# A change to a kernel

A Trainium2 kernel in raw Bass. Each change is traced through the code before it is run; then its result is given, and at the end why.

## The inputs

From the reference program:

~~~python
D_MODEL = 1024
BATCH = 1
SEQ = 256
DEPTH = 2
HEAD_DIM = 64
GRID_W = 64
Q_BLOCK = 128
EPS = 1e-6
NEG_BIG = -1e30
F_MIN = 1e-6
A_HEADS = 6
A_KV_HEADS = 2
ROPE_THETA = 10000.0
B_HEADS = 4
B_KEY_DIM = 64
B_CHUNK = 64
C_HEADS = 6
C_KV_HEADS = 2
C_BRANCHES = ((128, 1), (512, 4), (2048, 16))
D_FF = 2816
CONV_W = 3
A_W = A_HEADS * HEAD_DIM
B_W = B_HEADS * HEAD_DIM
B_K = B_HEADS * B_KEY_DIM
C_W = C_HEADS * HEAD_DIM
MIX_W = A_W + B_W + C_W
SPLITS = (A_W, A_KV_HEADS * HEAD_DIM, A_KV_HEADS * HEAD_DIM,
          B_K, B_K, B_K, B_W, B_W,
          C_W, C_KV_HEADS * HEAD_DIM, C_KV_HEADS * HEAD_DIM)
IN_W = sum(SPLITS)
CONV_CH = 512
CONV_K = 3
FOX_HEADS = 8
FOX_WIDTH = FOX_HEADS * HEAD_DIM
EVEN_IN = 3 * CONV_CH + 3 * FOX_WIDTH + FOX_HEADS
NSA_GROUPS = 4
NSA_HPG = 4
NSA_HEADS = NSA_GROUPS * NSA_HPG
NSA_WIDTH = NSA_HEADS * HEAD_DIM
NSA_KV = NSA_GROUPS * HEAD_DIM
CMP_LEN = 32
CMP_STRIDE = 16
SLC_LEN = 64
SLC_TOPN = 16
WINDOW = 512
SLC_QCHUNK = 16
def setup_inputs(seed=0):
    out = dict(first_inputs(seed))
    for name, value in second_inputs(seed + 1).items():
        if name != "x":
            out[name + "_2"] = value
    return out
def setup_inputs(seed=0):
    import zlib
    import numpy as np
    out = dict(_drawn_inputs(seed))
    spreads = {}
    factors = {'norm_g': 4.089,
     'a_q_norm': 8.0,
     'a_k_norm': 8.0,
     'b_out_norm': 8.0,
     'c_q_norm': 8.0,
     'c_k_norm': 8.0,
     'conv_b': 5.767,
     'ada_b_2': 5.015,
     'norm_g_2': 2.739,
     'even_q_g_2': 56.248,
     'even_k_g_2': 56.525,
     'odd_b_gate_2': 64.0,
     'odd_q_g_2': 47.817,
     'odd_k_g_2': 43.206,
     'odd_cmp_pos_2': 50.295,
     'rel_table_2': 26.28,
     'even_b_f_2': 30.912,
     'odd_cmp_w1_2': 3.312,
     'odd_cmp_w2_2': 2.738,
     'peer_w_q_2': 3.102,
     'peer_keys_2': 3.149,
     'peer_u_2': 3.807,
     'peer_v_2': 3.122}
    for name, (base, spread) in spreads.items():
        noise = np.random.default_rng([zlib.crc32(name.encode()), seed]).standard_normal(out[name].shape)
        drawn = base * np.exp(spread * noise) if base else spread * noise
        out[name] = jnp.asarray(drawn.astype(out[name].dtype))
    for name, factor in factors.items():
        out[name] = (out[name] * factor).astype(out[name].dtype)
    return out
~~~

## The kernel

This version passes the check below. Parts that the changes do not touch are left out, as marked.

~~~python
import math
from contextlib import ExitStack
import numpy as np
import concourse.bass as bass
from concourse import mybir
F32 = mybir.dt.float32
BF16 = mybir.dt.bfloat16
U32 = mybir.dt.uint32
ALU = mybir.AluOpType
ACT = mybir.ActivationFunctionType
AX = mybir.AxisListType
P = 128
D = 1024
T = 256
HD = 64
DC = D // P
TT = T // P
DEPTH = 2
EPS = 1e-6
F_MIN = 1e-6
NEG = -1e30
FF = 2816
FC = FF // P
GRID_W = 64
SCALE = HD ** -0.5
UNIT = 1024
RING = 8
ADA_RING = 4
ADA = 6 * DC
N_CMP, CMP_LEN, CMP_STRIDE = 15, 32, 16
NSA_H, REL_BUCKETS, REL_MAX = 16, 32, 128
PH, NK, TOPK = 8, 128, 16
NDEC, NLEV = 6, 8
# ... lines 34 to 47 left out
NS = sum(n for _, n in SETS)
ND = T - NS
# ... lines 50 to 52 left out
GATES = ND // 4
GPG = GATES // (NG // 2)
def columns():
# ... lines 56 to 69 stand in the diff
    return at, n
COL, N_COL = columns()
CONST = {}
# ... lines 73 to 78 left out
N_ALIBI, N_LM, N_CAUSAL = 6 * 384, 6 * P, 384
def constants():
    out = np.zeros((P, N_CONST), np.float32)
    put = lambda name, v: out[:, CONST[name][0]:CONST[name][1]].__setitem__(slice(None), v)
# ... lines 83 to 95 left out
    row, col = (t // GRID_W).astype(np.float32), (t % GRID_W).astype(np.float32)
# ... lines 97 to 126 left out
    al = -slopes[None, :, None] * np.abs(d)[:, None, :] + logm[:, None, :]
    al = np.where(m[:, None, :] > 0, al, NEG).astype(np.float32)
# ... lines 129 to 144 left out
def lay_out(x):
    A = np.asarray
# ... lines 147 to 152 left out
    dup = lambda v: np.concatenate([v, v])
    lo = lambda v: np.concatenate([v, np.zeros_like(v)])
    hi = lambda v: np.concatenate([np.zeros_like(v), v])
    ch = lambda v: v.reshape(-1, P).T
    for l in range(DEPTH):
        def put(name, v):
            v = v if v.ndim == 2 else v[:, None]
            par[:v.shape[0], COL[name, l]:COL[name, l] + v.shape[1]] = v
        put("ng1", ch(g["norm_g"][l, 0])); put("ng2", ch(g["norm_g"][l, 1]))
        for j in range(3):
# ... lines 163 to 169 stand in the diff
    for l in range(DEPTH):
        par[:, COL["bada", DEPTH + l]:COL["bada", DEPTH + l] + ADA] = ch(g["ada_b_2"][l])
    def put(name, v):
        v = v if v.ndim == 2 else v[:, None]
# ... lines 174 to 184 stand in the diff
    out["params"] = par
    out["consts"] = constants()
# ... lines 187 to 192 left out
    units = []
    for l in range(DEPTH):
        w = g["w_in"][l]
        cut = np.split(w, np.cumsum([384, 128, 128, 256, 256, 256, 256, 256, 384, 128]), 1)
        aq, ak, av, bq, bff, bfb, bi, bg, cq, ck, cv = cut
# ... lines 198 to 215 left out
    units = []
# ... lines 217 to 222 left out
    units = []
# ... lines 224 to 247 left out
    keys = np.zeros((DEPTH, P, 2, NK), f32)
# ... lines 249 to 260 left out
def build(nc, io, out):
    ctx = ExitStack()
    with ctx:
        sb = lambda name, shape, dt=F32: ctx.enter_context(nc.sbuf_tensor(name, shape, dt))
        sems = {}
        def sem(name):
            if name not in sems:
                sems[name] = ctx.enter_context(nc.semaphore(name))
            return sems[name]
# ... lines 270 to 288 left out
        def place(*shape):
            n = int(np.prod(shape))
            v = arena[:, top[0]:top[0] + n]
            top[0] += n
            assert top[0] <= 128 * T, top[0]
            if len(shape) == 1:
                return v
            names = "abcde"[:len(shape)]
            return v.rearrange(f"p ({' '.join(names)}) -> p {' '.join(names)}", **dict(zip(names[1:], shape[1:])))
        const = lambda name: consts[:, CONST[name][0]:CONST[name][1]]
        ident, ones, blk, rot = const("ident"), const("ones"), const("blk"), const("rot")
        cos, sin, iota, half, lvl = const("cos"), const("sin"), const("iota"), const("half"), const("lvl")
        sel8 = const("sel8").rearrange("p (h m) -> p h m", h=8)
        cmask = const("cmask").rearrange("p (t n) -> p t n", t=TT)
        def col(name, l=None, k=0, n=1):
            at = COL[name if l is None else (name, l)] + k
            return params[:, at:at + n]
# ... lines 306 to 309 left out
        alibi = mixc[:, 0:N_ALIBI].rearrange("p (h x) -> p h x", h=6)
# ... lines 311 to 313 left out
        mixT = place(DC, T)
# ... lines 315 to 320 left out
        pr = place(4, 2, T)
        pt = place(2, 2, 2, P)
        oB = place(2, T)
        assert top[0] <= after_levels
# ... lines 325 to 334 stand in the diff
        Cx = place(4, T + 1)
        C2 = place(4, T)
        ATd, ATo = place(4, TT, P), place(4, TT, P)
# ... lines 338 to 349 left out
        top[0] = mixers
# ... lines 351 to 365 stand in the diff
        cbias = place(TT, NSA_H, 16)
# ... lines 367 to 412 left out
        HALF = NK // 2
# ... lines 414 to 421 left out
        lev = [ctx.enter_context(nc.psum_tensor(f"lev{i}", [P, 1024], F32)) for i in range(2)]
# ... lines 423 to 435 stand in the diff
                plan(("norm", o), 1, t)
        for l in range(DEPTH):
            if l == 0:
                plan(("norm", 0), 1)
            plan(("in", l), 7)
            plan(("statA", l), 2)
            plan(("in", l), 2, 7)
# ... lines 443 to 452 stand in the diff
            plan(("down", l), 3)
            plan_halves(2 * l + 2)
        for k in FOX_ORDER:
# ... lines 456 to 462 stand in the diff
            plan(("pq", 0), 1, k)
            if k:
                plan(("ps", 0), 1, k - 1)
        plan(("ps", 0), 5, 3)
        plan(("norm", 6), 1)
        beside = {3: [("kc", 1, 0), ("vc", 2, 0)], 4: [("statK", 1, 0)], 6: [("statN", 4, 0)], 8: [("statN", 2, 4)],
                  10: [("cs", 2, 0)], 9: [("ct", 1, 0)]}
        for k in NSA_ORDER:
# ... lines 471 to 477 stand in the diff
            plan(("pq", 1), 1, k)
            if k:
                plan(("ps", 1), 1, k - 1)
        plan(("ps", 1), 5, 3)
# ... lines 482 to 502 stand in the diff
        def nsa_units():
            us = []
            for c in range(8):
                g2, j = c // 4, c % 4
# ... lines 507 to 513 stand in the diff
                                       first=br == 0, last=br == 1))
            return us
        keys_of = lambda un: un.bias.shape[-1] if un.bias is not None else T
# ... lines 517 to 520 left out
        def scores_read(u):
            if biased[u]:
                return sem("scores_read"), 2 * sum(biased[:u + 1])
            return sem("exp_ready"), 2 * (u + 1)
# ... lines 525 to 542 left out
            def seq(ins, signal=chain, value=None):
                if value is None:
                    n[signal] = n.get(signal, 0) + 1
                    ins.then_inc(sem(signal), 1)
                    eng.wait_ge(sem(signal), n[signal])
                else:
                    ins.then_inc(signal, 1)
                    eng.wait_ge(signal, value)
# ... lines 551 to 627 left out
        def _(pe):
            state = {"unit": -1, "pending": 0, "held": 0}
            def mm(o, lhsT, rhs, start=True, stop=True, signal=None, **kw):
                ins = nc.tensor.matmul(o, lhsT, rhs, start=start, stop=stop, **kw)
                if signal is not None:
                    ins.then_inc(signal, 1)
                elif state["pending"]:
                    ins.then_inc(sem("units_used"), 1)
                    state["pending"] -= 1
# ... lines 637 to 646 left out
            def open_job(*j):
                if job[j] >= 4:
                    pe.wait_ge(freed(*j)[0], freed(*j)[1] - 1)
                return bank_of(*j)
# ... lines 651 to 705 left out
            def stat(name, l, n, ready, value, src=sq):
                pe.wait_ge(sem(ready), value)
                for i in range(n):
                    b = open_job(name, l, i)
                    mm(b[:, :], blk, src[:, 2 * i:2 * i + 2], signal=filled(name, l, i)[0])
            def start_tiles():
# ... lines 712 to 719 left out
                for c, i in steps:
# ... lines 721 to 723 left out
                    ins = nc.tensor.matmul(b[i // 2][:, i % 2 * T:(i % 2 + 1) * T], ring[:, i, c], hT[:, c],
                                           start=False, stop=True, skip_group_check=True)
                    if c == DC - 1:
                        ins.then_inc(filled("in", 0, i // 2)[0] if i % 2 else sem("units_used"), 2 if i in (2, 4, 6) else 1)
                state["unit"] = RING - 1
            def level(l, k):
                g = l * NLEV + k
# ... lines 731 to 737 stand in the diff
                    pe.wait_ge(sem("queries_decayed"), l * NDEC + at + 1)
                kk, qq = (fk, qB) if k == 5 else (ek[:, at % 2], eq[:, at % 2])
                side = slice(0, HD) if k == 6 else slice(HD, P) if k == 7 else slice(0, P)
                out_ = lev[g % 2][:, :].rearrange("p (h t q) -> p h t q", h=4, t=TT)
                for h in range(4):
                    for t in range(TT):
                        s = 1 - t if k == 0 else t
                        mm(out_[:, h, t], kk[side, h, s * P:(s + 1) * P], qq[side, h, t * P:(t + 1) * P],
                           signal=sem("lev_filled") if h == 3 and t == 1 else None)
            def attention(name, us, u0, beside={}):
                n, jobs = len(us), 0
                for step in range(n + 4):
                    if step in beside:
                        beside[step]()
                    if step < n:
                        u, un = u0 + step, us[step]
# ... lines 754 to 792 stand in the diff
                if l == 0:
# ... lines 794 to 803 left out
                for k in range(4, 11):
# ... lines 805 to 819 left out
                    if k == 8:
                        stat("statC", l, 2, "sqC", l + 1)
                        pe.wait_ge(sem("normA"), l + 1)
                        for i in range(2):
                            b = open_job("rot", l, i)
                            mm(b[:, :], rot, rawA[:, 2 * i:2 * i + 2], signal=filled("rot", l, i)[0])
                for k in (6, 7):
# ... lines 827 to 844 stand in the diff
                for k in range(3):
                    b = open_job("out", l, k)
# ... lines 847 to 1007 left out
            first_tiles(("fin", FOX_ORDER[0]), 4)
# ... lines 1009 to 1012 left out
                    tile_nat(b, 1, filled("fin", k)[0])
                elif k == 12:
                    tile_T(b, 0, hT, filled("fin", k)[0])
                else:
                    tile_T(b, 0, hT, None)
                    tile_T(b, 1, hT, filled("fin", k)[0])
# ... lines 1019 to 1023 left out
            pe.wait_ge(sem("qkF"), 1)
# ... lines 1025 to 1091 left out
                    tile_nat(b, 1, filled("nin", k)[0])
                elif k == 10:
                    tile_nat(b, 0, filled("nin", k)[0])
                else:
                    tile_T(b, 0, hT, None, first=k == 0, h0=48)
                    tile_T(b, 1, hT, filled("nin", k)[0])
# ... lines 1098 to 1109 left out
            pe.wait_ge(sem("kN_ready"), 1)
# ... lines 1111 to 1122 left out
        def _(act):
            seq = counter(act, "act_chain")
            A = nc.scalar.activation
            def wait(*sv):
                act.wait_ge(*sv)
            def norm(o):
                A(tiny[:, :], epsc[:, :], ACT.Sqrt).then_inc(sem("act_free"), 1)
# ... lines 1130 to 1159 left out
                wait(*freed("half", o, 0))
# ... lines 1161 to 1167 left out
                        square(3, half_of(1), "sq_ready")
                root(1, half_of(1))
# ... lines 1170 to 1175 stand in the diff
            def roots(dst, name, l, n):
                for i in range(n):
                    wait(*filled(name, l, i))
                    A(dst[:, 2 * i:2 * i + 2], bank_of(name, l, i)[:, :].rearrange("p (a t) -> p a t", a=2), ACT.Sqrt,
                      bias=epsc[:, :], scale=1.0 / HD).then_inc(freed(name, l, i)[0], 1)
            def decay(l, k):
                m = P >> k
                wait(sem("diffs"), l * NDEC + k + 1)
                if k >= 2:
                    wait(sem("lev_filled"), l * NLEV + k - 1)
                if k == NDEC - 1:
                    for dst, c in ((eq, 8), (ek, 9)):
                        A(dst[:, k % 2], dl[:, k % 2], ACT.Exp, scale=lvl[:, c:c + 1]).then_inc(sem("decays"), 2)
# ... lines 1189 to 1196 left out
            def attention(name, us, u0, beside={}):
# ... lines 1198 to 1200 left out
                for un in us:
# ... lines 1202 to 1204 left out
                    else:
                        mids += 1
                        ends.append((sem("pv_mid"), mids))
                for step in range(n + 3):
                    if step in beside:
                        beside[step]()
                    if step < n:
# ... lines 1212 to 1219 stand in the diff
                                A(pr[:, u % 4, hh, 0:nk], sc[:, u % 2, hh, 0:nk], ACT.Exp, bias=nmax[:, u % 4, hh:hh + 1], scale=-1.0,
                                  accum_out=sums[:, u % 4, hh:hh + 1]).then_inc(sem("exp_ready"), 1)
                            else:
                                A(pr[:, u % 4, hh, 0:nk], S(u)[:, hh, 0:nk], ACT.Exp, bias=nmax[:, u % 4, hh:hh + 1],
                                  accum_out=sums[:, u % 4, hh:hh + 1]).then_inc(sem("exp_ready"), 1)
# ... lines 1225 to 1234 stand in the diff
                    A(sP[:, k // 4, 2 * (k % 4):2 * (k % 4) + 2], bank_of("ps", p, k)[:, :]
                      .rearrange("p (h s k) -> p h s k", h=2, s=2), ACT.Copy).then_inc(freed("ps", p, k)[0], 1)
# ... lines 1237 to 1252 left out
                for k in range(2):
                    A(staged[:, 512 * k:512 * (k + 1)], lev[0][0:NS, 512 * k:512 * (k + 1)], ACT.Copy).then_inc(sem("xn_staged"), 1)
# ... lines 1255 to 1285 left out
                        A(chT[:, 0, at], src[:, 0, of], ACT.Copy, scale=-1.0).then_inc(sem("act_free"), 1)
# ... lines 1287 to 1315 left out
            for l in range(DEPTH):
# ... lines 1317 to 1320 left out
                for k in range(2):
                    wait(sem("fx_ready"), 2 * l + k + 1)
                    A(fk[:, 2 * k:2 * k + 2], fk[:, 2 * k:2 * k + 2], ACT.Exp).then_inc(sem("f_exp"), 1)
# ... lines 1324 to 1326 left out
                A(C2, fk, ACT.Ln).then_inc(sem("logf"), 1)
                for k in (2, 3) if l else ():
                    drain(qB[:, 2 * k - 4:2 * k - 2], "in", l, k)
                for k in range(4, 11):
                    if l == 0 and k == 10:
                        decay(l, 5)
                    if k < 6:
                        drain(rawA[:, 2 * (k - 4):2 * (k - 4) + 2], "in", l, k)
                    elif k < 8:
# ... lines 1336 to 1357 stand in the diff
                            .then_inc(freed("in", l, k)[0], 1)
                    if l and k < 10:
                        decay(l, k - 4)
                    if k == 5:
                        wait(*freed("in", l, 5))
                        A(sq[:, 0:4], rawA, ACT.Square).then_inc(sem("sqA"), 1)
                    if k == 6:
                        roots(rsq, "statA", l, 2)
                    if k == 7:
                        wait(*freed("in", l, 7))
                        A(sq[:, 0:4], rawC, ACT.Square).then_inc(sem("sqC"), 1)
# ... lines 1369 to 1373 left out
                def outputs_B():
                    wait(*filled("ob", l, 0))
                    ob = bank_of("ob", l, 0)[:, :].rearrange("p (a t) -> p a t", a=2)
                    seq(A(oB, ob, ACT.Copy))
                    A(sq[:, 0:2], ob, ACT.Square).then_inc(sem("sqB"), 1)
                    wait(sem("sqB"), l + 1)
                    act.sem_inc(freed("ob", l, 0)[0], 1)
                def finish_B():
                    A(rsq[:, 0:2], bank_of("statB", l, 0)[:, :].rearrange("p (a t) -> p a t", a=2), ACT.Sqrt,
                      bias=epsc[:, :], scale=1.0 / HD).then_inc(freed("statB", l, 0)[0], 1)
                def prepare_B():
                    wait(*filled("statB", l, 0))
                    A(tiny[:, :], epsc[:, :], ACT.Sqrt).then_inc(sem("act_free"), 1)
# ... lines 1387 to 1392 left out
                for k in range(FC):
# ... lines 1394 to 1397 left out
                    for hh in range(2):
                        n = hh * FC + k
                        A(cv[:, g % 4, hh], bank_of("up", l, k)[:, hh * T:(hh + 1) * T], ACT.Identity,
                          bias=col("cb", l, n), scale=col("cw1", l, n)).then_inc(sem("conv_mid"), 1)
# ... lines 1402 to 1409 left out
                wait(sem("z_ready"), gp - 1)
# ... lines 1411 to 1420 stand in the diff
                if k not in (4, 5, 12):
                    wait(*filled("fin", k))
                if k < 2:
                    A(cbT[:, 2 * k:2 * k + 2], pair(b), ACT.Copy).then_inc(freed("fin", k)[0], 1)
                elif k < 4:
                    A(prod[:, 2 * k - 4:2 * k - 2], pair(b), ACT.Copy).then_inc(freed("fin", k)[0], 1)
                elif 6 <= k < 10:
                    A(rawF[:, 2 * k - 12:2 * k - 10], pair(b), ACT.Copy).then_inc(freed("fin", k)[0], 1)
                    if k == 9:
                        wait(*freed("fin", 9))
                        A(sq, rawF, ACT.Square).then_inc(sem("sqF"), 1)
                elif k == 12:
                    wait(sem("f_abs"), 1)
                    A(lsig, lsig, ACT.Exp, scale=-1.0).then_inc(sem("f_e"), 1)
# ... lines 1435 to 1443 stand in the diff
                        A(rsF[:, 2 * i:2 * i + 2], pair(bank_of("statF", i)), ACT.Sqrt, bias=epsc[:, :], scale=1.0 / HD)\
# ... lines 1445 to 1451 left out
            for t in range(TT):
                last = bias[:, :, P * (TT - 1 - t) + CMP_LEN - 1:T:CMP_STRIDE]
                A(cbias[:, t, :, 0:last.shape[-1]], last, ACT.Copy).then_inc(sem("cbias_ready"), 1)
            for k in NSA_ORDER:
                if k == "w1":
# ... lines 1457 to 1464 left out
                    for c in range(2):
                        A(hidrep[:, c, :, 0:N_CMP], hid[:, 1, c].unsqueeze(1).broadcast_to([P, 8, N_CMP]), ACT.Copy)\
                            .then_inc(sem("hidrep_ready") if c else sem("act_free"), 1)
# ... lines 1468 to 1476 left out
                wait(*filled("nin", k))
                if k < 2:
                    A(kvc[:, k, 0], b[:, 0:T].rearrange("p (n s) -> p s n", s=CMP_STRIDE), ACT.Copy).then_inc(sem("act_free"), 1)
                    A(kvc[:, k, 1], b[:, T:2 * T].rearrange("p (n s) -> p s n", s=CMP_STRIDE), ACT.Copy).then_inc(freed("nin", k)[0], 1)
                elif k < 6:
                    A(rawQ[:, 2 * k - 4:2 * k - 2], pair(b), ACT.Copy).then_inc(freed("nin", k)[0], 1)
# ... lines 1483 to 1490 stand in the diff
                    A(kcn, kb, ACT.Copy).then_inc(sem("kcn_ready"), 1)
                    seq(A(kcsq, kb, ACT.Square), *freed("kc", 0))
                    act.sem_inc(sem("kcsq_ready"), 1)
                    for c in range(2):
                        wait(*filled("vc", c))
                        A(vrep[:, c], bank_of("vc", c)[:, 0:P], ACT.Copy).then_inc(freed("vc", c)[0], 1)
                elif k == 4:
                    wait(*filled("statK", 0))
                    A(kcrs, bank_of("statK", 0)[:, 0:2 * N_CMP].rearrange("p (c n) -> p c n", c=2), ACT.Sqrt, bias=epsc[:, :],
                      scale=1.0 / HD).then_inc(freed("statK", 0)[0], 1)
                elif k == 5:
                    wait(*freed("nin", 5))
                    A(sq, rawQ, ACT.Square).then_inc(sem("sqN"), 1)
# ... lines 1504 to 1508 left out
                elif k == 7:
                    wait(*freed("nin", 7))
                    A(sq[:, 0:4], rawK.rearrange("p a c t -> p (a c) t"), ACT.Square).then_inc(sem("sqN"), 1)
# ... lines 1512 to 1568 left out
        def _(dve):
            V = nc.vector
            seq = counter(dve, "dve_chain")
            def wait(*sv):
                dve.wait_ge(*sv)
# ... lines 1574 to 1651 left out
                        wait(sem("scores_filled"), u + 1)
# ... lines 1653 to 1696 left out
            for c in range(DC):
# ... lines 1698 to 1702 left out
                if c == 0:
                    wait(*freed("norm", 0, 0))
# ... lines 1705 to 1712 stand in the diff
                    wait(sem("consts_in"), 16)
# ... lines 1714 to 1740 left out
                    seq(V.scalar_tensor_tensor(out=rawA[:, 0:3], in0=rawA[:, 0:3], scalar=col("aq", l), in1=rsq[:, 0:3],
                                               op0=ALU.mult, op1=ALU.mult))
                    seq(V.scalar_tensor_tensor(out=rawA[:, 3], in0=rawA[:, 3], scalar=col("ak", l), in1=rsq[:, 3],
                                               op0=ALU.mult, op1=ALU.mult), "normA")
                def roots_C(k):
                    wait(*freed("statC", l, 1))
                    seq(V.reciprocal(rsq[:, k], rsq[:, k]))
# ... lines 1748 to 1756 stand in the diff
                    wait(*filled("rot", l, i))
                    x2, r2 = rawA[:, 2 * i:2 * i + 2], ropec[:, 2 * i:2 * i + 2]
# ... lines 1759 to 1770 stand in the diff
                    if step < NDEC:
# ... lines 1772 to 1778 left out
                    if step >= 2:
# ... lines 1780 to 1782 left out
                        src = lev[g % 2][:, :].rearrange("p (h t q) -> p h t q", h=4, t=TT)
                        if k < 2:
                            seq(V.tensor_copy((ATo, ATd)[k], src), "lev_freed")
# ... lines 1786 to 1789 left out
                    if 0 <= step - 1 < NDEC:
# ... lines 1791 to 1794 left out
                        V.tensor_tensor(ek[:, k % 2], ek[:, k % 2], fk, ALU.mult).then_inc(sem("keys_decayed"), 1)
# ... lines 1796 to 1802 left out
                    seq(V.scalar_tensor_tensor(out=oB, in0=oB, scalar=col("bo", l), in1=rsq[:, 0:2], op0=ALU.mult, op1=ALU.mult))
# ... lines 1804 to 1811 left out
                for k in range(FC):
# ... lines 1813 to 1815 left out
                    for hh in range(2):
# ... lines 1817 to 1821 left out
                        fin = V.scalar_tensor_tensor(out=c[:, 0:T - 1], in0=u[:, 1:T], scalar=col("cw2", l, n),
# ... lines 1823 to 1825 left out
                        else:
                            seq(fin)
                    do_ada(ADA_TURNS[l][1 + k])
# ... lines 1829 to 1840 stand in the diff
                picks[0] += 1
# ... lines 1842 to 1927 left out
            def experts(p):
# ... lines 1929 to 1983 left out
                def weigh(step):
                    n = 2 * p * GATES + step
                    half, q = step // GATES, step % GATES
                    dst = acts[:, half * HALF:(half + 1) * HALF, 4 * q:4 * q + 4]
# ... lines 1988 to 2010 left out
            seq(V.memset(cum, 0.0))
            for i, (t0, n) in enumerate(SETS):
# ... lines 2013 to 2019 stand in the diff
            seq(V.tensor_scalar(cum[R8], bank_of("fin", 12)[R8, 0:T], col("bf")[R8], None, ALU.add), *freed("fin", 12))
            seq(V.scalar_tensor_tensor(out=lsig, in0=cum, scalar=-1.0, in1=cum, op0=ALU.mult, op1=ALU.max), "f_abs")
# ... lines 2022 to 2025 left out
            seq(V.tensor_tensor(lsig[R8], cum[R8], lsig[R8], ALU.subtract))
            seq(V.tensor_tensor_scan(cum[R8], lsig[R8], fzero[R8], 0.0, ALU.add, ALU.add))
# ... lines 2028 to 2034 stand in the diff
                x = prod[:, 2 * i:2 * i + 2]
                seq(V.tensor_tensor(x, x, pair(bank_of("fin", 4 + i)), ALU.mult), *freed("fin", 4 + i))
            fcw = lambda j, c: col("fcw", None, 4 * j + c)
# ... lines 2038 to 2042 left out
            wait(*freed("fin", 1))
            seq(V.tensor_tensor(mixT[:, 0:4], cmid, cbT, ALU.mult), "conv_out")
            wait(*freed("fin", 11))
            dve.sem_inc(sem("vF_ready"), 1)
# ... lines 2047 to 2053 stand in the diff
            seq(V.memset(hidrep, 0.0), "nsa_zero")
            norm(6)
# ... lines 2056 to 2071 left out
            wait(*freed("statN", 3))
            seq(V.reciprocal(rsQ, rsQ))
# ... lines 2074 to 2081 stand in the diff
                    *(freed("nin", 10) if t else ()))
            seq(V.tensor_scalar(gates, gates, -80.0, -1.0, ALU.max, ALU.mult), "g_pre")
# ... lines 2084 to 2123 left out
~~~

## The check

Each version is built for the chip and then run in the instruction-level simulator with its race detector on. The run must end, and the outputs must be finite and agree with the reference within bounds. A version can fail by a data race, a semaphore race, a deadlock, NaN or inf, wrong values, a read of memory that it has not written, or a refusal by the build. The simulator fills memory that was never written with NaN and refuses most reads of bytes that still belong to an earlier tile.

## Change 1, to the kernel above

~~~diff
--- before.py
+++ after.py
@@ -56,14 +56,14 @@
     at, n = {}, 0
     for l in range(DEPTH):
         for name, k in (("ng1", DC), ("ng2", DC), ("cw0", 2 * FC), ("cw1", 2 * FC), ("cw2", 2 * FC), ("cb", 2 * FC),
-                        ("aq", 1), ("ak", 1), ("cq", 1), ("ck_lo", 1), ("ck_hi", 1), ("bo", 1), ("lb", 4)):
+                        ("aq", 1), ("ak", 1), ("cq", 1), ("ck", 1), ("bo", 1), ("lb", 4)):
             at[name, l] = n
             n += k
     for l in range(2 * DEPTH):
         at["bada", l] = n
         n += ADA
-    for name, k in (("png", 4 * DC), ("fcw", 12), ("fq", 1), ("fk_lo", 1), ("fk_hi", 1), ("bf", 1),
-                    ("nq", 1), ("nkc_lo", 1), ("nkc_hi", 1), ("nks_lo", 1), ("nks_hi", 1), ("nkw_lo", 1), ("nkw_hi", 1),
+    for name, k in (("png", 4 * DC), ("fcw", 12), ("fq", 1), ("fk", 1), ("bf", 1),
+                    ("nq", 1), ("nkc_lo", 1), ("nkc_hi", 1), ("nks", 1), ("nkw", 1),
                     ("bgate", 48), ("pos", 2 * CMP_LEN)):
         at[name] = n
         n += k
@@ -163,7 +163,7 @@
             put(f"cw{j}", ch(g["conv_w"][l, j]))
         put("cb", ch(g["conv_b"][l]))
         put("aq", dup(g["a_q_norm"][l])); put("ak", dup(g["a_k_norm"][l]))
-        put("cq", dup(g["c_q_norm"][l])); put("ck_lo", lo(g["c_k_norm"][l])); put("ck_hi", hi(g["c_k_norm"][l]))
+        put("cq", dup(g["c_q_norm"][l])); put("ck", dup(g["c_k_norm"][l]))
         put("bo", dup(g["b_out_norm"][l]))
         put("lb", np.concatenate([g["b_lb"][0, l].reshape(4, HD).T, g["b_lb"][1, l].reshape(4, HD).T], 0))
         put("bada", ch(g["b_ada"][l]))
@@ -174,11 +174,11 @@
         par[:v.shape[0], COL[name]:COL[name] + v.shape[1]] = v
     put("png", ch(g["norm_g_2"].reshape(-1)))
     put("fcw", np.concatenate([ch(g["even_conv_w_2"][0, j]) for j in range(3)], 1))
-    put("fq", dup(g["even_q_g_2"][0])); put("fk_lo", lo(g["even_k_g_2"][0])); put("fk_hi", hi(g["even_k_g_2"][0]))
+    put("fq", dup(g["even_q_g_2"][0])); put("fk", dup(g["even_k_g_2"][0]))
     put("bf", g["even_b_f_2"][0])
     put("nq", dup(g["odd_q_g_2"][0]))
-    for i, n in enumerate(("nkc", "nks", "nkw")):
-        put(n + "_lo", lo(g["odd_k_g_2"][0, i])); put(n + "_hi", hi(g["odd_k_g_2"][0, i]))
+    put("nkc_lo", lo(g["odd_k_g_2"][0, 0])); put("nkc_hi", hi(g["odd_k_g_2"][0, 0]))
+    put("nks", dup(g["odd_k_g_2"][0, 1])); put("nkw", dup(g["odd_k_g_2"][0, 2]))
     put("bgate", np.broadcast_to(g["odd_b_gate_2"][0], (P, 48)))
     pos = g["odd_cmp_pos_2"][0]
     put("pos", np.concatenate([dup(pos[0].T), dup(pos[1].T)], 1))
@@ -325,10 +325,9 @@
         top[0] = after_levels
         mixers = top[0]
         rawA, rawC = place(4, T), place(4, T)
-        vA, vC = place(TT, 2, P), place(TT, 2, P)
-        kzA, kzC = place(2, T), place(2, T)
+        vAC = place(2, TT, P)
         rsq = place(4, T)
-        vB = place(TT, 4, P)
+        vB = place(TT, 2, P)
         fk = place(4, T)
         qB = place(4, T)
         gB = place(2, T)
@@ -351,15 +350,13 @@
         cbT, prod, cmid = place(4, T), place(4, T), place(4, T)
         rawF = place(8, T)
         rsF = place(8, T)
-        kzF = place(4, 2, T)
-        vF = place(4, TT, 2, P)
+        vF = place(4, TT, P)
         cum, lsig, fzero = place(T), place(T), place(T)
         top[0] = mixers
         rawQ, rsQ = place(8, T), place(8, T)
         kvc = place(2, 3, CMP_STRIDE, T // CMP_STRIDE)
         rawK = place(2, 2, T)
-        kzN = place(2, 2, 2, T)
-        vN = place(2, 2, TT, 2, P)
+        vN = place(2, 2, TT, P)
         Vc = place(2, 4, P)
         top[0] = 0
         bias = place(NSA_H, T)
@@ -423,13 +420,20 @@
         four = ctx.enter_context(nc.psum_tensor("banks", [P, 2048], F32))
         banks = [four[:, 512 * i:512 * (i + 1)] for i in range(4)]
         gate_banks = [[lev[k][:, :] for k in range(2)], [four[:, 1024 * k:1024 * (k + 1)] for k in range(2)]]
-        S = lambda u: lev[0][:, 512 * (u % 2):512 * (u % 2) + 512].rearrange("p (h k) -> p h k", h=2)
-        PTb = lambda u: lev[1][:, 512 * (u % 2):512 * (u % 2) + 512].rearrange("p (h c q) -> p h c q", h=2, c=2)
+        S = lambda u: lev[u % 2][:, :].rearrange("p (h k) -> p h k", h=2)[:, :, 0:T]
         job = {}
         NATT = 12
         def plan(name, n, first=0):
             for i in range(first, first + n):
                 job[name + (i,)] = len(job)
+        def plan_attention(name, n, units=1, beside={}):
+            for step in range(n + 4):
+                for other in beside.get(step, ()):
+                    plan(other, 1)
+                if 0 <= step - 3 < n:
+                    plan(("pt", *name), 1, step - 3)
+                if 0 <= step - 4 < n and (step - 4) % units == 0:
+                    plan(name, 1, (step - 4) // units)
         def plan_halves(o):
             for t in range(TT):
                 plan(("half", o), 1, t)
@@ -443,10 +447,7 @@
             plan(("statC", l), 2)
             plan(("rot", l), 2)
             plan(("in", l), 2, 9)
-            plan(("ob", l), 1)
-            plan(("att", l), 8)
-            plan(("statB", l), 1)
-            plan(("att", l), NATT - 8, 8)
+            plan_attention(("att", l), NATT, 1, {2: [("ob", l)], NATT: [("statB", l)]})
             plan(("out", l), 3)
             plan_halves(2 * l + 1)
             plan(("up", l), FC)
@@ -456,7 +457,7 @@
             plan(("fin",), 1, k)
             if k == 0:
                 plan(("statF",), 4)
-        plan(("attF",), 8)
+        plan_attention(("attF",), 8)
         plan(("foxout",), 3)
         plan_halves(5)
         for k in range(4):
@@ -471,7 +472,7 @@
             plan(("cmp",) if k == "w1" else ("nin",), 2 if k == "w1" else 1, 0 if k == "w1" else k)
             for name, n, first in beside.get(k, ()):
                 plan((name,), n, first)
-        plan(("attN",), 16)
+        plan_attention(("attN",), 32, 2)
         plan(("nsaout",), 3)
         plan_halves(7)
         for k in range(4):
@@ -482,21 +483,22 @@
         bank_of = lambda *j: banks[job[j] % 4]
         filled = lambda *j: (sem(f"filled{job[j] % 4}"), job[j] // 4 + 1)
         freed = lambda *j: (sem(f"freed{job[j] % 4}"), job[j] // 4 + 1)
+        PTb = lambda *j: bank_of("pt", *j)[:, :].rearrange("p (h c q) -> p h c q", h=2, c=2)
         class Unit:
-            def __init__(self, q, kz, v, bias, out, gate=None, forget=None, pre=None, first=True, last=True):
-                self.q, self.kz, self.v, self.bias, self.out = q, kz, v, bias, out
+            def __init__(self, q, keys, v, bias, out, gate=None, forget=None, pre=None, first=True, last=True):
+                self.q, self.keys, self.v, self.bias, self.out = q, keys, v, bias, out
                 self.gate, self.forget, self.pre, self.first, self.last = gate, forget, pre, first, last
         window = lambda t: slice(P - P * t, P - P * t + T)
         def units_of(l):
             us = []
-            for q, kz, v, al, o in ((rawA, kzA, vA, None, 0), (rawC, kzC, vC, alibi, 5)):
+            for q, v, al, o in ((rawA, vAC[:, 0], None, 0), (rawC, vAC[:, 1], alibi, 5)):
                 for p in range(3):
                     for t in range(TT):
                         b = None if al is None else al[:, p::3, window(t)]
-                        us.append(Unit(q[:, p, t * P:(t + 1) * P], kz, v, b, mixT[:, o + p, t * P:(t + 1) * P]))
+                        us.append(Unit(q[:, p, t * P:(t + 1) * P], q[:, 3], v, b, mixT[:, o + p, t * P:(t + 1) * P]))
             return us
         def fox_units():
-            return [Unit(rawF[:, c, t * P:(t + 1) * P], kzF[:, c], vF[:, c],
+            return [Unit(rawF[:, c, t * P:(t + 1) * P], rawF[:, 4 + c], vF[:, c],
                          causal[:, P - P * t:2 * P].unsqueeze(1).broadcast_to([P, 2, P * (t + 1)]),
                          mixT[:, 4 + c, t * P:(t + 1) * P], forget=(2 * c, 2 * c + 1))
                     for c in range(4) for t in range(TT)]
@@ -507,7 +509,7 @@
                 for t in range(TT):
                     for br in range(2):
                         at = (8 * g2 + j) * 3 + 1 + br
-                        us.append(Unit(rawQ[:, c, t * P:(t + 1) * P], kzN[:, br, g2], vN[:, br, g2],
+                        us.append(Unit(rawQ[:, c, t * P:(t + 1) * P], rawK[:, br, g2], vN[:, br, g2],
                                        bias[:, 2 * c:2 * c + 2, :] if t else bias[:, 2 * c:2 * c + 2, P:T],
                                        mixT[:, c, t * P:(t + 1) * P], gate=gates[:, t, at:at + 13:12],
                                        pre=(Vc[:, g2, j], pcT[:, t, g2]) if br == 0 else None,
@@ -731,7 +733,7 @@
                 if g >= 2:
                     pe.wait_ge(sem("lev_freed"), g - 1)
                 if l > 0 and k < 2:
-                    pe.wait_ge(sem("pt_ready"), l * NATT)
+                    pe.wait_ge(*scores_read(l * NATT - 1))
                 at = min(k, NDEC - 1)
                 if k != 5:
                     pe.wait_ge(sem("keys_decayed"), l * NDEC + at + 1)
@@ -754,39 +756,41 @@
                         nk = keys_of(un)
                         if u >= 2:
                             pe.wait_ge(*scores_read(u - 2))
+                        f = un.forget is not None
                         for hh in range(2):
-                            f = un.forget is not None
-                            mm(S(u)[:, hh, 0:nk], un.q, un.kz[:, hh, 0:nk], stop=not f,
+                            side = slice(hh * HD, (hh + 1) * HD)
+                            mm(S(u)[:, hh, 0:nk], un.q[side], un.keys[side, 0:nk], stop=not f,
                                signal=sem("scores_filled") if hh and not f else None)
-                            if f:
-                                mm(S(u)[:, hh, 0:nk], sel8[:, un.forget[hh]], cum[:, 0:nk], start=False,
-                                   signal=sem("scores_filled") if hh else None)
+                        for hh in range(2 if f else 0):
+                            mm(S(u)[:, hh, 0:nk], sel8[:, un.forget[hh]], cum[:, 0:nk], start=False,
+                               signal=sem("scores_filled") if hh else None)
                     if 0 <= step - 3 < n:
                         u, un = u0 + step - 3, us[step - 3]
                         nc_ = keys_of(un) // P
                         pe.wait_ge(sem("probs_ready"), 2 * (u + 1))
-                        if u >= 2:
-                            pe.wait_ge(sem("pt_ready"), u - 1)
+                        j = ("pt", *name, step - 3)
+                        open_job(*j)
                         for hh in range(2):
                             for c in range(nc_):
-                                ins = nc.tensor.transpose(PTb(u)[:, hh, c], pr[:, u % 4, hh, c * P:(c + 1) * P], ident)
+                                ins = nc.tensor.transpose(PTb(*name, step - 3)[:, hh, c], pr[:, u % 4, hh, c * P:(c + 1) * P], ident)
                                 if hh and c == nc_ - 1:
-                                    ins.then_inc(sem("pt_filled"), 1)
+                                    ins.then_inc(filled(*j)[0], 1)
                     if 0 <= step - 4 < n:
                         u, un = u0 + step - 4, us[step - 4]
                         nc_ = keys_of(un) // P
-                        pe.wait_ge(sem("pt_ready"), u + 1)
+                        pe.wait_ge(*freed("pt", *name, step - 4))
                         if un.first:
                             j = (*name, jobs)
                             jobs += 1
                             ob = open_job(*j)
                         if un.pre is not None:
                             mm(ob[:, 0:P], un.pre[0], un.pre[1], True, False)
-                        for hh in range(2):
-                            for c in range(nc_):
+                        for c in range(nc_):
+                            for hh in range(2):
+                                side = slice(hh * HD, (hh + 1) * HD)
                                 end = hh and c == nc_ - 1
-                                mm(ob[:, 0:P], un.v[:, c, hh], pt[:, u % 2, hh, c],
-                                   un.first and un.pre is None and hh + c == 0, bool(end) and un.last,
+                                mm(ob[side, 0:P], un.v[:, c, side], pt[:, u % 2, hh, c],
+                                   un.first and un.pre is None and c == 0, c == nc_ - 1 and un.last,
                                    None if not end else filled(*j)[0] if un.last else sem("pv_mid"))
             pe.wait_ge(sem("ones_in"), 16)
             for l in range(DEPTH):
@@ -827,18 +831,18 @@
                     level(l, k)
                 pe.wait_ge(sem("lev_freed"), NLEV * (l + 1) - 1)
                 pe.wait_ge(sem("qkA"), l + 1)
-                pe.wait_ge(sem("vz_ready"), l + 1)
+                pe.wait_ge(*freed("in", l, 9))
                 def outputs_B():
-                    pe.wait_ge(sem("lev_freed"), NLEV * (l + 1))
                     b = open_job("ob", l, 0)
                     for cc in range(2):
                         for t in range(TT):
-                            for i, (h, s, at) in enumerate([(2 * cc + k, t if dd else 1 - t, ATd if dd else ATo)
-                                                            for k in range(2) for dd in range(2)]):
-                                mm(b[:, cc * T + t * P:cc * T + (t + 1) * P], vB[:, s, h], at[:, h, t], i == 0, i == 3,
-                                   filled("ob", l, 0)[0] if cc and t and i == 3 else None)
+                            for dd, (s, at) in enumerate(((1 - t, ATo), (t, ATd))):
+                                for k in range(2):
+                                    side = slice(k * HD, (k + 1) * HD)
+                                    mm(b[side, cc * T + t * P:cc * T + (t + 1) * P], vB[:, s, cc, side], at[:, 2 * cc + k, t],
+                                       dd == 0, dd == 1, filled("ob", l, 0)[0] if cc and t and dd and k else None)
                 attention(("att", l), units_of(l), l * NATT,
-                          {2: outputs_B, NATT: lambda: stat("statB", l, 1, "sqB", l + 1),
+                          {1: lambda: pe.wait_ge(sem("lev_freed"), NLEV * (l + 1)), 2: outputs_B, NATT: lambda: stat("statB", l, 1, "sqB", l + 1),
                            6: lambda: pe.wait_ge(sem("qkC"), l + 1)})
                 mixed = {c: [freed("att", l, 2 * (c if c < 3 else c - 2) + t) for t in range(TT)] for c in (0, 1, 2, 5, 6, 7)}
                 mixed[3] = [(sem("mixB"), l + 1)]
@@ -1170,6 +1174,8 @@
                 for c in range(DC):
                     wait(sem("h_scaled"), 8 * o + c + 1)
                     shift(c, half_of(1), "h_ready")
+            def values(v, b, signal):
+                A(v, b[:, :].rearrange("p (i t c) -> p i t c", i=2, t=TT), ACT.Copy).then_inc(signal, 1)
             def drain(dst, *j):
                 wait(*filled(*j))
                 A(dst, bank_of(*j)[:, :], ACT.Copy).then_inc(freed(*j)[0], 1)
@@ -1212,8 +1218,8 @@
                         u, nk = u0 + step, keys_of(us[step])
                         if not biased[u]:
                             wait(sem("max_ready"), u + 1 - sum(biased[:u]))
-                        if u >= 4:
-                            wait(sem("pt_filled"), u - 3)
+                        if step >= 4:
+                            wait(*filled("pt", *name, step - 4))
                         for hh in range(2):
                             if biased[u]:
                                 wait(sem("scores_read"), 2 * sum(biased[:u]) + hh + 1)
@@ -1225,10 +1231,11 @@
                     if 0 <= step - 3 < n:
                         u = u0 + step - 3
                         nc_ = keys_of(us[step - 3]) // P
-                        wait(sem("pt_filled"), u + 1)
+                        wait(*filled("pt", *name, step - 3))
                         if step - 3 >= 2:
                             wait(*ends[step - 5])
-                        A(pt[:, u % 2, :, 0:nc_], PTb(u)[:, :, 0:nc_], ACT.Copy).then_inc(sem("pt_ready"), 1)
+                        A(pt[:, u % 2, :, 0:nc_], PTb(*name, step - 3)[:, :, 0:nc_], ACT.Copy)\
+                            .then_inc(freed("pt", *name, step - 3)[0], 1)
             def experts(p):
                 def scores(k):
                     wait(*filled("ps", p, k))
@@ -1336,22 +1343,10 @@
                         drain(rawC[:, 2 * (k - 6):2 * (k - 6) + 2], "in", l, k)
                     elif k == 8:
                         wait(*filled("in", l, k))
-                        b = bank_of("in", l, k)
-                        for i, v in enumerate((vA, vC)):
-                            for hh in range(2):
-                                src = b[:, i * T:(i + 1) * T].rearrange("p (t c) -> p t c", t=TT)[:, :, hh * HD:(hh + 1) * HD]
-                                ins = A(v[:, :, hh, hh * HD:(hh + 1) * HD], src, ACT.Copy)
-                                last = i == 1 and hh == 1
-                                ins.then_inc(freed("in", l, k)[0] if last else sem("act_free"), 1)
+                        values(vAC, bank_of("in", l, k), freed("in", l, k)[0])
                     elif k == 9:
                         wait(*filled("in", l, k))
-                        b = bank_of("in", l, k)
-                        for i in range(2):
-                            for hh in range(2):
-                                src = b[:, i * T:(i + 1) * T].rearrange("p (t c) -> p t c", t=TT)[:, :, hh * HD:(hh + 1) * HD]
-                                ins = A(vB[:, :, 2 * i + hh, hh * HD:(hh + 1) * HD], src, ACT.Copy)
-                                last = i == 1 and hh == 1
-                                ins.then_inc(freed("in", l, k)[0] if last else sem("vz_ready") if i == 1 and hh == 0 else sem("act_free"), 1)
+                        values(vB.rearrange("p t i c -> p i t c"), bank_of("in", l, k), freed("in", l, k)[0])
                     else:
                         wait(*filled("in", l, k))
                         A(gB, bank_of("in", l, k)[:, :].rearrange("p (a t) -> p a t", a=2), ACT.Copy)\
@@ -1411,10 +1406,6 @@
                 A(sa[:, gp % 2], cv[:, gp % 4, 0], ACT.Silu).then_inc(sem("a_silu"), 1)
             def pair(b):
                 return b[:, :].rearrange("p (a t) -> p a t", a=2)
-            def values(v, b, i, signal):
-                for hh in range(2):
-                    src = b[:, i * T:(i + 1) * T].rearrange("p (t c) -> p t c", t=TT)[:, :, hh * HD:(hh + 1) * HD]
-                    A(v[:, :, hh, hh * HD:(hh + 1) * HD], src, ACT.Copy).then_inc(signal if hh and signal else sem("act_free"), 1)
             norm(4)
             for k in FOX_ORDER:
                 b = bank_of("fin", k)
@@ -1435,9 +1426,7 @@
                     wait(sem("f_e1"), 1)
                     A(lsig, lsig, ACT.Ln).then_inc(sem("f_ln"), 1)
                 elif k >= 10:
-                    wait(sem("vF_zero"), 1)
-                    values(vF[:, 2 * k - 20], b, 0, None)
-                    values(vF[:, 2 * k - 19], b, 1, freed("fin", k)[0])
+                    values(vF[:, 2 * k - 20:2 * k - 18], b, freed("fin", k)[0])
                 if k == 0:
                     for i in range(4):
                         wait(*filled("statF", i))
@@ -1483,8 +1472,7 @@
                 elif k < 8:
                     A(rawK[:, k - 6], pair(b), ACT.Copy).then_inc(freed("nin", k)[0], 1)
                 else:
-                    values(vN[:, k - 8, 0], b, 0, None)
-                    values(vN[:, k - 8, 1], b, 1, freed("nin", k)[0])
+                    values(vN[:, k - 8], b, freed("nin", k)[0])
                 if k == 3:
                     wait(*filled("kc", 0))
                     kb = bank_of("kc", 0)[:, 0:2 * N_CMP].rearrange("p (c n) -> p c n", c=2)
@@ -1705,8 +1693,7 @@
                     seq(V.reciprocal(rstd[:, :], std[:, :]), "rstd_first")
             for l in range(DEPTH):
                 def clear():
-                    for z in (vA, vC, vB, Cx[:, :, 0:1]):
-                        seq(V.memset(z, 0.0))
+                    seq(V.memset(Cx[:, :, 0:1], 0.0))
                 if l:
                     clear()
                 if l == 0:
@@ -1748,9 +1735,7 @@
                 def norm_C():
                     seq(V.scalar_tensor_tensor(out=rawC[:, 0:3], in0=rawC[:, 0:3], scalar=col("cq", l), in1=rsq[:, 0:3],
                                                op0=ALU.mult, op1=ALU.mult))
-                    seq(V.scalar_tensor_tensor(out=kzC[:, 0], in0=rawC[:, 3], scalar=col("ck_lo", l), in1=rsq[:, 3],
-                                               op0=ALU.mult, op1=ALU.mult))
-                    seq(V.scalar_tensor_tensor(out=kzC[:, 1], in0=rawC[:, 3], scalar=col("ck_hi", l), in1=rsq[:, 3],
+                    seq(V.scalar_tensor_tensor(out=rawC[:, 3], in0=rawC[:, 3], scalar=col("ck", l), in1=rsq[:, 3],
                                                op0=ALU.mult, op1=ALU.mult), "qkC")
                 def rotary_A(i):
                     bc = lambda v: v.unsqueeze(1).broadcast_to([P, 2, T])
@@ -1759,12 +1744,8 @@
                     seq(V.tensor_tensor(r2, bank_of("rot", l, i)[:, :].rearrange("p (a t) -> p a t", a=2), bc(sin), ALU.mult),
                         freed("rot", l, i)[0], freed("rot", l, i)[1])
                     wait(sem("cos_done"), 2 * l + i + 1)
-                    seq(V.tensor_tensor(x2, x2, r2, ALU.add))
-                def keys_A():
-                    rotary_A(1)
-                    seq(V.tensor_scalar(kzA[:, 0], rawA[:, 3], half[:, 0:1], None, ALU.mult))
-                    seq(V.tensor_scalar(kzA[:, 1], rawA[:, 3], half[:, 1:2], None, ALU.mult), "qkA")
-                turn = lambda: (rotary_A(0), keys_A())
+                    seq(V.tensor_tensor(x2, x2, r2, ALU.add), *(("qkA",) if i else ()))
+                turn = lambda: (rotary_A(0), rotary_A(1))
                 beside = {3: norm_A, 7: turn} if l else {7: lambda: roots_C(3)}
                 before = {} if l else {2: norm_A, 4: turn}
                 for step in range(NLEV + 2):
@@ -1829,12 +1810,8 @@
                 if l == 0:
                     mods(0, 5, 6)
                 residual(2 * l + 2, ("down", l), l, 5, ADA_TURNS[l][1 + FC:], lambda: mods(l + 1, 0, 6))
-            def k_norms(dst, raw, rs, lo, hi):
-                for hh, g in enumerate((lo, hi)):
-                    last = V.scalar_tensor_tensor(out=dst[:, :, hh], in0=raw, scalar=g, in1=rs, op0=ALU.mult, op1=ALU.mult)
-                    if hh == 0:
-                        seq(last)
-                return last
+            def normed(raw, rs, gain):
+                return V.scalar_tensor_tensor(out=raw, in0=raw, scalar=gain, in1=rs, op0=ALU.mult, op1=ALU.mult)
             picks = [0]
             def pick(ins, behind=1):
                 ins.then_inc(sem("pick_chain"), 1)
@@ -2013,7 +1990,6 @@
                 seq(V.tensor_reduce(folds[:, t0:t0 + n], ident.rearrange("p (s n) -> p n s", n=n), AX.X, ALU.add))
             for i, at in enumerate((const("first"), iota[:, 0:TOPK])):
                 seq(V.tensor_copy(steps[:, i], at.unsqueeze(2).broadcast_to([P, TOPK, HB])))
-            seq(V.memset(vF, 0.0), "vF_zero")
             pair = lambda b: b[:, :].rearrange("p (a t) -> p a t", a=2)
             wait(*filled("fin", 12))
             R8 = slice(0, 8)
@@ -2028,7 +2004,7 @@
             wait(*freed("statF", 3))
             seq(V.reciprocal(rsF, rsF))
             seq(V.scalar_tensor_tensor(out=rawF[:, 0:4], in0=rawF[:, 0:4], scalar=col("fq"), in1=rsF[:, 0:4], op0=ALU.mult, op1=ALU.mult))
-            seq(k_norms(kzF, rawF[:, 4:8], rsF[:, 4:8], col("fk_lo"), col("fk_hi")), "qkF")
+            seq(normed(rawF[:, 4:8], rsF[:, 4:8], col("fk")), "qkF")
             for i in range(2):
                 wait(*freed("fin", 2 + i))
                 wait(*filled("fin", 4 + i))
@@ -2047,7 +2023,6 @@
             attention(("attF",), fox_units(), F0)
             residual(5, ("foxout",), 2, 2, (6, 5, 5, 0), lambda: mods(3, 0, 6))
             experts(0)
-            seq(V.memset(vN, 0.0))
             seq(V.memset(kvc[:, :, 2], 0.0))
             seq(V.memset(cbias, NEG))
             seq(V.memset(pcs, 0.0))
@@ -2074,8 +2049,8 @@
             seq(V.scalar_tensor_tensor(out=rawQ, in0=rawQ, scalar=col("nq"), in1=rsQ, op0=ALU.mult, op1=ALU.mult), "q_ready")
             wait(*freed("statN", 5))
             seq(V.reciprocal(rsQ[:, 0:4], rsQ[:, 0:4]))
-            seq(k_norms(kzN[:, 0], rawK[:, 0], rsQ[:, 0:2], col("nks_lo"), col("nks_hi")))
-            seq(k_norms(kzN[:, 1], rawK[:, 1], rsQ[:, 2:4], col("nkw_lo"), col("nkw_hi")), "kN_ready")
+            seq(normed(rawK[:, 0], rsQ[:, 0:2], col("nks")))
+            seq(normed(rawK[:, 1], rsQ[:, 2:4], col("nkw")), "kN_ready")
             wait(*filled("nin", 10))
             for t in range(TT):
                 seq(V.tensor_tensor(gates[:, t], bank_of("nin", 10)[:, t * P:t * P + 48], col("bgate", None, 0, 48), ALU.add),
~~~

### Trace

1. The hunks in order:
   - `columns` and `lay_out`: lo/hi key gains become dup'd `ck`, `fk`, `nks`, `nkw`. `nkc_lo/hi` stay.
   - Arena: `kzA/kzC/kzF/kzN` go. `vAC`, `vB`, `vF`, `vN` lose their zero halves.
   - PSUM: `S(u)` takes all of `lev[u % 2]`, one head per bank. `PTb` moves into the four-bank ring, with `plan_attention` numbering the jobs.
   - Units read raw keys.
   - `level`: `pt_ready` becomes `scores_read`.
   - PE attention: scores by row half, PV by column half, `pt_filled`/`pt_ready` become `filled`/`freed`.
   - `outputs_B`: column halves, with its `lev_freed` wait moved to step 1.
   - ACT: one copy per value bank.
   - DVE: value memsets and masked keys go, norms run in place.

2. Gains. `kz[hh]` was the key tile with the other 64 rows zeroed. Now `un.q[side]` meets `un.keys[side]` over the same 64 rows. `dup` fills both halves, so each head sees its former product. `keys` is `rawA[:, 3]`, `rawC[:, 3]`, `rawF[:, 4 + c]` or `rawK[:, br, g2]`, each of width T. The printed code gives `nkc_lo/hi` both a column and a value.

3. Do the row halves conflict in PSUM? Rows 0-63 and 64-127 form different row tiles, and the Trainium skill's PSUM page says different row tiles must not access one bank together. `lev[u % 2]` viewed as (h, 512) puts head 0 in its first bank and head 1 in its second, so the two writes miss each other. The fox `sel8` matmul uses all rows, is issued after both halves and adds to a bank opened with `start=True`. Nothing else clears that bank in between.

4. Who last held `lev`? `u0` is 0 or 12 for the layers, so unit `u0` takes `lev[0]`, last written by level 6. PE waits `lev_freed >= NLEV * (l + 1) - 1`, which covers level 6. Unit `u0+1` takes `lev[1]`, level 7's buffer, and the new step 1 entry waits `NLEV * (l + 1)` before the scores are issued, since `beside[step]()` comes first. In layer 1, levels 0 and 1 wait `scores_read(11)`. Unit 11 is biased, so the value is 2*6 = 12 and follows the reads of unit 10 too.

5. Job order in layer attention. `plan_attention` gives, per step, the beside job, then pt, then att. Step 2: ob. Step 3: pt0. Step 4: pt1, att0. Step 5: pt2, att1. PE runs `beside[step]()`, then `open_job` for pt, then for att, in the same order. Step 12 gives statB, pt9, att8 in both. Step 15 gives att11 only. The keys agree: `("pt", "att", l, i)` both times.

6. Does the shorter ring lock up? The usual case is att(k) opening at step k+4 and needing att(k-2) freed. PE has then issued scores up to k+4, so an evacuation of unit k-2 by DVE step k+4 suffices. Its PV was issued two steps before. For pt(k) the predecessor is pt(k-2), freed by ACT after `ends` for unit k-4, whose PV is already issued. This closes for any evacuation lag of at most six steps. The DVE attention loop is left out.

7. The side jobs. pt2 at PE step 5 is four jobs after ob, so it needs ob freed. ACT does that in `outputs_B` after `sqB`, which must come by ACT step 5. Near the end the jobs run att7, statB, pt9, att8, pt10, att9, so att9 at PE step 13 needs statB freed. ACT's `finish_B` must come before it needs pt11, that is by its step 14. PE fills statB at the head of step 12. The table of ACT steps is left out, so this stays open as the tightest point. Nothing printed places either call too late.

8. NSA with `units=2`: pt0; pt1, att0; pt2; pt3, att1; pt4. `un.first` is true at even units only, matching `(step - 4) % 2 == 0`; 32 units give 16 jobs. pt4 at step 7 needs att0, whose second unit's PV was at step 5. pt6 at step 9 needs att1, closed at step 7. The same six-step lag suffices.

9. Counts per bank. Each pt job gives one `filled` increment, on the last transpose, and one `freed`, on the ACT copy. A later job in that bank opens only after this `freed`, so increments by ACT and DVE on one `freed` semaphore stay ordered. ACT's guard on `pr[:, u % 4]` waits `filled` for pt step-4, which is the previous holder. For steps 0 to 3, ACT's previous loop already waited for every pt of its attention.

10. PV accumulation. `ob[side, 0:P]` with `un.v[:, c, side]` has K = 128, 64 columns, output start partition 0 or 64. At c = 0 each half clears only its own two quadrants, since the skill's zero region is bank × quadrants written. c = 1 then adds. With `pre`, the full 128-partition matmul clears first and both halves add; the window unit has `first=False` and adds as well. The signal sits on hh = 1 of the last c, the last issued, and matmuls complete in program order.

11. `outputs_B`: per (cc, t) the order is dd0 k0, dd0 k1, dd1 k0, dd1 k1. Each half starts and then adds with no other start in its quadrants between. Does `vB[:, s, cc, side]` match the old `vB[:, s, 2cc + k]`? The copy's i index is the 128-column group, so yes. The signal needs cc, t, dd and k all 1, which is the final matmul.

12. Value copies. A bank of 512 splits as i 2, t 2, c 128, and `vAC`, the rearranged `vB`, two slices of `vF`, and `vN[:, k - 8]` all have shape [2, 2, 128]. All bytes PV reads are written, so the lost memsets leave no NaN. PE's wait is `freed("in", l, 9)`, carried by the vB copy. The vAC copy precedes it on ACT, a strict FIFO queue per the skill, and its bank is released by its own increment. The removed `vF_zero` wait goes with its memset; no reader of it remains in print.

13. In-place norms. `rawC[:, 3]`, `rawF[:, 4:8]` and `rawK` were squared before the stat matmuls whose `freed` DVE waits on. `rotary_A(1)` waits `filled("rot", l, 1)` and `cos_done` before rewriting `rawA[:, 2:4]`, then signals `qkA`. `qkC`, `qkF` and `kN_ready` each sit on the last key write.

14. Weighing: layouts, clears, counts and `lev` hand-over close in print. The riskiest new access is the pt job reusing ob's or att's bank, closed by `open_job`'s wait on `freed(*j)[1] - 1`. A deadlock through a late `outputs_B` or `finish_B` on ACT is the main remaining possibility. The forecast is a pass.

Verdict before the run: it passes the check (chance of passing: 72 in 100).

### Result

The version deadlocked.

~~~text
DeadlockException: Deadlock detected!
simulate(): machine quiescent with 47 timeline(s) still parked — deadlock:
  core 0 I-1109: parked on SemWait { wait: SyncWait { sync_type: semaphore, id: 121, ant_name: Some("units_used"), wait_mode: sem_ge_imm, wait_value: Some(518), wait_reg: None }, receive_overhead_ns: 0 }
  core 0 I-11241: parked on SemWait { wait: SyncWait { sync_type: semaphore, id: 136, ant_name: Some("filled0"), wait_mode: sem_ge_imm, wait_value: Some(61), wait_reg: None }, receive_overhead_ns: 8 }
  core 0 I-13252: parked on SemWait { wait: SyncWait { sync_type: semaphore, id: 235, ant_name: Some("rinv_ready"), wait_mode: sem_ge_imm, wait_value: Some(39), wait_reg: None }, receive_overhead_ns: 35 }
[cut]
~~~

## Trying a fix

`filled0 >= 61` belongs to job 240. Counting the plan, and taking thirteen keys in `FOX_ORDER` and eleven `nin` keys plus `"w1"` in `NSA_ORDER`, `attN` starts at 238, so 240 is its att0. `rinv_ready >= 39` fits NSA unit 6, likely held up behind that wait; the `units_used` wait is likely downstream. The list is cut. PE's new `j = ("pt", *name, step - 3)` overwrites the output job. At step 5 unit 1 has `first=False`, so `j` is not reset: its last PV increments `filled(*j)` of pt2, job 241 on bank 1, and att0 is never announced. Layer and fox units are all first, so they escape. The repair must keep the output job from step to step; a separate name for the transpose job does so.

~~~diff
--- before.py
+++ after.py
@@ -769,11 +769,11 @@
                         nc_ = keys_of(un) // P
                         pe.wait_ge(sem("probs_ready"), 2 * (u + 1))
-                        j = ("pt", *name, step - 3)
-                        open_job(*j)
+                        pj = ("pt", *name, step - 3)
+                        open_job(*pj)
                         for hh in range(2):
                             for c in range(nc_):
                                 ins = nc.tensor.transpose(PTb(*name, step - 3)[:, hh, c], pr[:, u % 4, hh, c * P:(c + 1) * P], ident)
                                 if hh and c == nc_ - 1:
-                                    ins.then_inc(filled(*j)[0], 1)
+                                    ins.then_inc(filled(*pj)[0], 1)
                     if 0 <= step - 4 < n:
                         u, un = u0 + step - 4, us[step - 4]
~~~

With `pj`, unit 1's last PV increments `filled0` for job 240, and bank 1 gets only pt2's increment for job 241. The same holds for all sixteen NSA outputs. pt4 (job 244) then opens after att0 is freed, which PE's step 5 has made possible. No count or space total changes. Layers and fox already ran to their end, so the remaining risk is mainly a race or a further deadlock that this one hid from NSA on, or wrong values anywhere. A pass is likely. Chance of passing: 88 in 100.

The patched version passed the check.

The pass confirms that separating `pj` from `j` cures the fault: each pair's output job now gets its own signal, and no order or overlap is given up. The key totals in the count were assumed from left-out lines. "No count or space total changes" is wrong on counts: att0's increment moves from `filled1` to `filled0`. No other printed place needs mending. The patched version was not run on a chip.

## Why change 1 failed

The deciding rule comes from the code: a wait needs its increment on its own semaphore. Before the change, only the `if un.first:` block assigned `j`, so the name outlived the step and served both units of a pair. A chip executing the failing version's counts would hang too, since the Trainium skill's hang page lists unsatisfiable semaphore waits as a cause; not run.

The trace in hindsight. Step 8 went wrong. It checked job numbering for `units=2` and took "att0, whose second unit's PV was at step 5" as filled, without evaluating `j` at that step.

Step 9 is incomplete: "Each pt job gives one `filled` increment" holds for the pt job, but pt2's bank receives a second one from the PV, which the step does not count. Had PE gone on, the later waiter on that bank, for pt5, could have passed early. Step 10 placed the signal on the right matmul and never asked which semaphore it names.

Step 14 said that the counts "close in print", which is false for att0 and for pt2's bank, and it named a late `outputs_B` or `finish_B` as the main deadlock risk. The patched version differs only in the renamed variable, so those calls were in time.

To carry over. When a block added to a loop assigns a name that another block keeps across iterations, evaluate that name at its use in an iteration where the older assignment is skipped, here the second unit of an NSA pair.
